# A change to a kernel

A Trainium2 kernel in Tile. Each change is traced through the code before it is run; then its result is given, and at the end why.

## The inputs

From the reference program:

~~~python
D_MODEL = 1024
BATCH = 1
SEQ = 1024
DEPTH = 2
D_MIX = D_MODEL
DN_HEADS = 4
DN_HEAD_DIM = 128
DN_WIDTH = DN_HEADS * DN_HEAD_DIM
DN_CONV = 4
CHUNK = 64
SC_WIDTH = D_MIX - DN_WIDTH
SC_GROUPS = 4
SC_GROUP_DIM = SC_WIDTH // SC_GROUPS
SC_CONV = 3
D_FF = ((8 * D_MODEL + 3 * 256 - 1) // (3 * 256)) * 256
W_IN_COLS = 4 * DN_WIDTH + 2 * DN_HEADS + 3 * SC_WIDTH
EPS = 1e-6
kernel_name = 'hybrid_gdn_shortconv_swiglu'
_drawn_inputs = setup_inputs
def setup_inputs(seed: int = 0) -> dict:
    key = jax.random.key(seed)
    ks = jax.random.split(key, 16)
    f32 = jnp.float32
    def nrm(k, shape, scale):
        return jax.random.normal(k, shape, f32) * scale
    def gain(k, shape):
        return 1.0 + 0.02 * jax.random.normal(k, shape, f32)
    x = nrm(ks[0], (BATCH, SEQ, D_MODEL), 1.0)
    norm1_g = gain(ks[1], (DEPTH, D_MODEL))
    w_in = nrm(ks[2], (DEPTH, D_MODEL, W_IN_COLS), D_MODEL ** -0.5)
    dn_conv_w = nrm(ks[3], (DEPTH, DN_CONV, 3 * DN_WIDTH), DN_CONV ** -0.5)
    dn_a_log = jnp.log(jax.random.uniform(ks[4], (DEPTH, DN_HEADS), f32, 1.0, 16.0))
    dt = jnp.exp(jax.random.uniform(ks[5], (DEPTH, DN_HEADS), f32, math.log(1e-3), math.log(1e-1)))
    dn_dt_bias = dt + jnp.log(-jnp.expm1(-dt))
    dn_norm_g = gain(ks[6], (DEPTH, DN_HEAD_DIM))
    sc_conv_w = nrm(ks[7], (DEPTH, SC_CONV, SC_WIDTH), SC_CONV ** -0.5)
    sc_norm_g = gain(ks[8], (DEPTH, SC_WIDTH))
    w_out = nrm(ks[9], (DEPTH, D_MIX, D_MODEL), D_MIX ** -0.5)
    norm2_g = gain(ks[10], (DEPTH, D_MODEL))
    ffn_w_gate = nrm(ks[11], (DEPTH, D_MODEL, D_FF), D_MODEL ** -0.5)
    ffn_w_up = nrm(ks[12], (DEPTH, D_MODEL, D_FF), D_MODEL ** -0.5)
    ffn_w_down = nrm(ks[13], (DEPTH, D_FF, D_MODEL), D_FF ** -0.5)
    final_norm_g = gain(ks[14], (D_MODEL,))
    return {'x': x, 'norm1_g': norm1_g, 'w_in': w_in, 'dn_conv_w': dn_conv_w,
            'dn_a_log': dn_a_log, 'dn_dt_bias': dn_dt_bias, 'dn_norm_g': dn_norm_g,
            'sc_conv_w': sc_conv_w, 'sc_norm_g': sc_norm_g, 'w_out': w_out,
            'norm2_g': norm2_g, 'ffn_w_gate': ffn_w_gate, 'ffn_w_up': ffn_w_up,
            'ffn_w_down': ffn_w_down, 'final_norm_g': final_norm_g}
def setup_inputs(seed=0):
    import zlib
    import numpy as np
    out = dict(_drawn_inputs(seed))
    spreads = {}
    factors = {'dn_norm_g': 5.197, 'sc_norm_g': 3.296, 'norm2_g': 3.07, 'final_norm_g': 2.871}
    for name, (base, spread) in spreads.items():
        noise = np.random.default_rng([zlib.crc32(name.encode()), seed]).standard_normal(out[name].shape)
        drawn = base * np.exp(spread * noise) if base else spread * noise
        out[name] = __import__('jax').numpy.asarray(drawn.astype(out[name].dtype))
    for name, factor in factors.items():
        out[name] = (out[name] * factor).astype(out[name].dtype)
    return out
~~~

## The kernel

This version passes the check below. Parts that the changes do not touch are left out, as marked.

~~~python
from contextlib import ExitStack
import concourse.bass as bass
import concourse.tile as tile
from concourse import mybir
from concourse.masks import make_identity
from concourse._compat import with_exitstack
F32 = mybir.dt.float32
F32R = mybir.dt.float32r
I32 = mybir.dt.int32
AF = mybir.ActivationFunctionType
ALU = mybir.AluOpType
AX = mybir.AxisListType
PSUM = bass.MemoryType.PSUM
DRAM = bass.MemoryType.DRAM
P = 128
T = 1024
D = 1024
KD = D // P
HALF = 512
NH = 4
NC = T // P
DFF = 2816
NF = DFF // P
EPS = 1e-6
BLK = 2
BASE = 32
NHB = 20
def dram_ap(t, offset, dims):
    a = t[:]
    return bass.AP(a.tensor, a.offset + offset, dims)
@with_exitstack
def tile_hybrid(ctx, tc, x, norm1_g, w_in, dn_conv_w, dn_a_log, dn_dt_bias, dn_norm_g,
                sc_conv_w, sc_norm_g, w_out, norm2_g, ffn_w_gate, ffn_w_up, ffn_w_down,
                final_norm_g, out):
    nc = tc.nc
    V, S, G, PE = nc.vector, nc.scalar, nc.gpsimd, nc.tensor
    dma = nc.sync.dma_start
    DEPTH = norm1_g.shape[0]
    const = ctx.enter_context(tc.tile_pool(name="const", bufs=1))
    ring = ctx.enter_context(tc.tile_pool(name="ring", bufs=4))
    hpool = ctx.enter_context(tc.tile_pool(name="hpool", bufs=NHB))
    sm = ctx.enter_context(tc.tile_pool(name="sm", bufs=2))
    wp = ctx.enter_context(tc.tile_pool(name="wp", bufs=1))
    pp = ctx.enter_context(tc.tile_pool(name="pp", bufs=1, space=PSUM))
    SB = {"y": 2, "th": 2, "pre": 2, "rb": 1, "x1": 2, "z": 4, "k": 5, "v": 1, "q": 5, "row": 1, "eta": 1,
          "sqp": 1, "kdec": 4, "v2": 4, "U": 4, "A": 4, "ub": 1, "yb": 1, "tb": 1, "Y": 4, "X": 1, "N": 1, "R": 1,
          "rr0": 1, "rr1": 1, "vn0": 1, "vn1": 1, "St": 6, "sqo": 1}
    PS = {"mm": 2, "fx": 1, "aux": 1, "ch0": 1, "ch1": 1, "o0": 1, "o1": 1}
    def sb(tag, name, shape=(P, HALF), dt=F32):
        return wp.tile(list(shape), dt, tag=tag, bufs=SB[tag], name=name)
    def ps_(tag, name, shape=(P, HALF)):
        return pp.tile(list(shape), F32, tag=tag, bufs=PS[tag], name=name)
    dram = ctx.enter_context(tc.tile_pool(name="dram", bufs=1, space=DRAM))
    ident = const.tile([P, P], F32, name="ident")
    make_identity(nc, ident)
    ones1 = const.tile([P, 1], F32, name="ones1")
    G.memset(ones1, 1.0)
    tri = const.tile([P, P], F32, name="tri")
    G.memset(tri, 1.0)
    G.affine_select(out=tri, in_=tri, compare_op=ALU.is_ge, fill=0.0, base=0,
                    pattern=[[1, P]], channel_multiplier=-1)
    nmask = {}
    for b in (32, 64):
        m = const.tile([P, P], F32, name=f"nmask{b}")
        G.memset(m, 0.0)
        for r in range(0, P, 2 * b):
            G.memset(m[r:r + b, r + b:r + 2 * b], -1.0)
        nmask[b] = m
    n_st1 = DEPTH * (8 + 8 + 48)
    n_st2 = DEPTH * (1 + 12 + 4)
    cst1 = const.tile([P, n_st1], F32, name="cst1")
    cst2 = const.tile([P, n_st2], F32, name="cst2")
    alog = const.tile([P, DEPTH, NH], F32, name="alog")
    dtb = const.tile([P, DEPTH, NH], F32, name="dtb")
    def c_norm1(l, k):
        return cst1[:, l * 8 + k:l * 8 + k + 1]
    def c_norm2(l, k):
        o = DEPTH * 8 + l * 8 + k
        return cst1[:, o:o + 1]
    def c_conv(l, j, c):
        o = DEPTH * 16 + l * 48 + j * 12 + c
        return cst1[:, o:o + 1]
    def c_og(l, k):
        o = l if k < 4 else DEPTH * 13 + l * 4 + (k - 4)
        return cst2[:, o:o + 1]
    def c_sconv(l, j, g):
        o = DEPTH + l * 12 + j * 4 + g
        return cst2[:, o:o + 1]
    xd = dram.tile([P, KD, T], F32, name="xd")
    od = [[dram.tile([P, HALF], F32, name=f"od{k}_{h}") for h in range(2)] for k in range(KD)]
    gd = [dram.tile([16, P], F32, name=f"gd{h}") for h in range(2)]
    USZ = 129 * 128
    ud = [dram.tile([4 * 129, 128], F32, name=f"ud{i}") for i in range(NH)]
    yd = [dram.tile([4 * 129, 128], F32, name=f"yd{i}") for i in range(NH)]
    wd = [dram.tile([4 * 129, 128], F32, name=f"wd{i}") for i in range(NH)]
    rd = [dram.tile([4, P], F32, name=f"rd{i}") for i in range(4)]
    NB = P // BASE
    def full_ap(t):
        return dram_ap(t, 0, [[128, 128], [USZ, 4], [1, 128]])
    def diag_ap(t):
        return dram_ap(t, 0, [[USZ // NB, 4 * NB], [128, BASE], [1, BASE]])
    def rsqrt(xin, shape, name, stream):
        y = sm.tile(shape, F32, tag=f"rs_y_{stream}", bufs=2, name=f"y_{name}")
        t = sm.tile(shape, F32, tag=f"rs_t_{stream}", bufs=1, name=f"t_{name}")
        h = sm.tile(shape, F32, tag=f"rs_h_{stream}", bufs=1, name=f"h_{name}")
        V.tensor_scalar(t.bitcast(I32), xin.bitcast(I32), 1, None, ALU.logical_shift_right)
        V.tensor_scalar(y.bitcast(I32), t.bitcast(I32), -1, 0x5F3759DF, ALU.mult, ALU.add)
        V.tensor_scalar(h, xin, -0.5, None, ALU.mult)
        for _ in range(3):
            V.tensor_tensor(t, y, y, ALU.mult)
            V.tensor_tensor(t, t, h, ALU.mult)
            V.scalar_tensor_tensor(y, t, 1.5, y, ALU.add, ALU.mult)
        return y
    def split_w(view, name, kd=KD, w=P):
        raw = ring.tile([P, kd, w], F32, tag="raw", bufs=3, name=f"raw_{name}")
        dma(raw, view)
        hi = ring.tile([P, kd, w], F32R, tag="whi", name=f"hi_{name}")
        lo = ring.tile([P, kd, w], F32R, tag="wlo", name=f"lo_{name}")
        S.copy(hi, raw)
        V.tensor_tensor(lo, raw, hi.bitcast(F32), ALU.subtract)
        return hi, lo
    def mm3(ps, w, m, n):
        for k in range(n):
            PE.matmul(ps, lhsT=w(k)[0], rhs=m(k)[0], start=k == 0, stop=False)
            PE.matmul(ps, lhsT=w(k)[0], rhs=m(k)[1], start=False, stop=False)
            PE.matmul(ps, lhsT=w(k)[1], rhs=m(k)[0], start=False, stop=k == n - 1)
    def hpair(name, k, half, ffn=False):
        if ffn and half == 1 and k == 2:
            t = sb("ub", f"hh_{name}_{k}", (P, 2, HALF), F32R)
            return t[:, 0, :], t[:, 1, :]
        if ffn and half == 1 and k > 2:
            return [sb(tag, f"h{p}_{name}_{k}", (P, HALF), F32R) for p, tag in (("hi", "k"), ("lo", "q"))]
        return [hpool.tile([P, HALF], F32R, tag="h", name=f"h{p}_{name}_{k}") for p in ("hi", "lo")]
    def row_r(ssq, name, stream="n"):
        m = sm.tile([P, 4], F32, tag="rr", bufs=2, name=f"rr_{name}")
        V.tensor_scalar(m, ssq, 1.0 / D, EPS, ALU.mult, ALU.add)
        y = sm.tile([P, 4], F32, tag="rowr", bufs=4, name=f"rowr_{name}")
        V.tensor_copy(y, rsqrt(m, [P, 4], name, stream))
        return y
    def make_h(xs, half, r, gain, tmp, bc, name, ffn=False):
        for c in range(4):
            PE.matmul(bc[:, c * P:(c + 1) * P], lhsT=r[:, c:c + 1].broadcast_to([P, P]), rhs=ident,
                      start=True, stop=True)
        res = []
        for k in range(KD):
            hi, lo = hpair(name, k, half, ffn)
            xk = xs(k)
            t = tmp(f"ht_{name}_{k}") if tmp else xk
            V.scalar_tensor_tensor(t, xk, gain(k), bc, ALU.mult, ALU.mult)
            S.copy(hi, t)
            (G if k % 2 else V).tensor_tensor(lo, t, hi.bitcast(F32), ALU.subtract)
            res.append((hi, lo))
        return res
    def wsl(w):
        return lambda k: (w[0][:, k, :], w[1][:, k, :])
    XT0 = ["U"] * 4 + ["row", "eta", "v", "sqp"]
    XT1 = ["Y"] * 4 + ["X", "N", "R", "sqo"]
    pre_w = {}
    def w_in_tile(l, c0, name, w=P):
        key = (l, name)
        if key not in pre_w:
            pre_w[key] = split_w(w_in[l][:, c0:c0 + w].rearrange("(k p) c -> p k c", p=P), name, w=w)
        return pre_w.pop(key)
    def w_in_early(l):
        for c0, name, w in ((2048, f"ba{l}_0", 8), (512, f"k{l}_0_0", P), (1024, f"v{l}_0_0", P)):
            pre_w[l, name] = split_w(w_in[l][:, c0:c0 + w].rearrange("(k p) c -> p k c", p=P), name, w=w)
    st1 = sb("rr0", "st1", (n_st1, P))
    st2 = sb("rr1", "st2", (n_st2, P))
    xts = []
    for c in range(4):
        xt = ring.tile([P, D], F32, tag="raw", bufs=3, name=f"xt_{c}") if c < 3 else sb("ub", f"xt_{c}", (P, D))
        dma(xt, x[0, c * P:(c + 1) * P, :])
        xts.append(xt)
    dma(st1[0:DEPTH * 8, :], norm1_g.rearrange("l (k p) -> (l k) p", p=P))
    dma(st1[DEPTH * 8:DEPTH * 16, :], norm2_g.rearrange("l (k p) -> (l k) p", p=P))
    dma(st1[DEPTH * 16:, :], dn_conv_w.rearrange("l j (c p) -> (l j c) p", p=P))
    dma(st2[0:DEPTH, :], dn_norm_g)
    dma(st2[DEPTH:DEPTH * 13, :], sc_conv_w.rearrange("l j (c p) -> (l j c) p", p=P))
    dma(st2[DEPTH * 13:, :], sc_norm_g.rearrange("l (c p) -> (l c) p", p=P))
    dma(alog, bass.AP(dn_a_log.tensor, dn_a_log.offset, [[0, P], [NH, DEPTH], [1, NH]]))
    dma(dtb, bass.AP(dn_dt_bias.tensor, dn_dt_bias.offset, [[0, P], [NH, DEPTH], [1, NH]]))
    xT0 = [sb(XT0[k], f"xT0_{k}") for k in range(KD)]
    ss = sm.tile([P, 4], F32, tag="ss0", name="ss0")
    for c, xt in enumerate(xts):
        sq = sb("yb", f"sq0_{c}", (P, D))
        S.activation(sq, xt, AF.Square, accum_out=ss[:, c:c + 1])
        for kk in range(2):
            ps = ps_(("ch0", "ch1", "o0", "o1")[(c * 2 + kk) % 4], f"xtp_{c}_{kk}", (P, 4, P))
            for k in range(4):
                PE.transpose(ps[:, k, :], xt[:, (kk * 4 + k) * P:(kk * 4 + k + 1) * P], ident)
            for k in range(4):
                (V.tensor_copy if k < 2 else S.copy)(xT0[kk * 4 + k][:, c * P:(c + 1) * P], ps[:, k, :])
    for st, cst, n in ((st1, cst1, n_st1), (st2, cst2, n_st2)):
        ps = ps_("aux", "cps")
        PE.transpose(ps[:, :n], st, ident[:n, :n])
        V.tensor_copy(cst, ps[:, :n])
    r = row_r(ss, "n1_0_0")
# ... lines 198 to 203 left out
    zero = sb("kdec", "zero", (P, 4, P))
    G.memset(zero, 0.0)
    for t in yd + wd:
        dma(full_ap(t), zero)
    rx1 = None
    for l in range(DEPTH):
        if True:
            w_l = w_in[l]
            hs = [h0, None]
            def tmp(tag, name, shape=(P, HALF)):
                return sb(tag, name, shape)
            def aux(name, shape=(P, HALF)):
                return ps_("aux", name, shape)
            def fx(name, shape=(P, HALF)):
                return ps_("fx", name, shape)
            def wcols(c0, n=P):
                return w_l[:, c0:c0 + n].rearrange("(k p) c -> p k c", p=P)
            beta = sm.tile([P, NC, NH], F32, tag="beta", name=f"beta{l}", bufs=1)
            gcum = sm.tile([P, NC, NH], F32, tag="gcum", name=f"gcum{l}", bufs=1)
            neta = sm.tile([P, NC, NH], F32, tag="neta", name=f"neta{l}", bufs=1)
            def ba(half):
                nm = f"{l}_{half}"
                wba = w_in_tile(l, 2048, f"ba{nm}", 8)
                ps = ps_("mm", f"ba_ps{nm}", (8, HALF))
                mm3(ps, wsl(wba), lambda k: hs[half][k], KD)
                rows = tmp("th", f"ba_rows{nm}", (8, HALF))
                S.copy(rows, ps)
                tp = fx(f"ba_tp{nm}", (P, 4, 8))
                for c in range(4):
                    PE.transpose(tp[:, c, :], rows[:, c * P:(c + 1) * P], ident[:8, :8])
                sh = [P, 4, NH]
                def st(tag):
                    return sm.tile(sh, F32, tag=f"ba_{tag}", bufs=1, name=f"{tag}{nm}")
                hsl4 = slice(half * 4, half * 4 + 4)
                e = st("e")
                V.tensor_scalar(e, tp[:, :, 0:NH], -87.0, None, ALU.max)
                S.activation(e, e, AF.Exp, scale=-1.0)
                V.tensor_scalar(e, e, 1.0, None, ALU.add)
                V.reciprocal(beta[:, hsl4, :], e)
                y, w, s, s2, p_ = st("y"), st("w"), st("s"), st("s2"), st("p")
                V.tensor_tensor(y, tp[:, :, NH:], dtb[:, l:l + 1, :].broadcast_to(sh), ALU.add)
                S.activation(w, y, AF.Abs)
                S.activation(w, w, AF.Exp, scale=-1.0)
                V.tensor_scalar(s, w, 2.0, None, ALU.add)
                V.reciprocal(s, s)
                V.tensor_tensor(s, s, w, ALU.mult)
                V.tensor_tensor(s2, s, s, ALU.mult)
                V.tensor_scalar(p_, s2, 2.0 / 17, 2.0 / 15, ALU.mult, ALU.add)
                for n in (13, 11, 9, 7, 5, 3, 1):
                    V.tensor_tensor(p_, p_, s2, ALU.mult)
                    V.tensor_scalar(p_, p_, 2.0 / n, None, ALU.add)
                V.tensor_tensor(p_, p_, s, ALU.mult)
                V.scalar_tensor_tensor(y, y, 0.0, p_, ALU.max, ALU.add)
                V.scalar_tensor_tensor(y, y, -1.0, alog[:, l:l + 1, :].broadcast_to(sh), ALU.mult, ALU.mult)
                gps = fx(f"gps{nm}")
                PE.matmul(gps[:, :16], lhsT=tri, rhs=y.rearrange("p c h -> p (c h)"), start=True, stop=True)
                V.tensor_copy(gcum[:, hsl4, :], gps[:, :16].rearrange("p (c h) -> p c h", h=NH))
                gtp = fx(f"gtp{nm}", (16, HALF))
                PE.transpose(gtp[:, :P], gcum[:, hsl4, :].rearrange("p c h -> p (c h)"), ident)
                grow = sm.tile([16, P], F32, tag="grow", bufs=1, name=f"grow{nm}")
                V.tensor_copy(grow, gtp[:, :P])
                dma(gd[half][:], grow)
                S.activation(neta[:, hsl4, :], gcum[:, hsl4, :], AF.Exp)
                V.tensor_scalar(neta[:, hsl4, :], neta[:, hsl4, :], -1.0, None, ALU.mult)
            def proj(w, half, name):
                ps = ps_("mm", f"ps_{name}")
                mm3(ps, wsl(w), lambda k: hs[half][k], KD)
                return ps
            halos = {}
            def halo_of(key):
                if key not in halos:
                    halos[key] = sm.tile([P, 3], F32, tag=f"halo{key}", bufs=1, name=f"halo{key}_{l}")
                return halos[key]
            def conv_silu(ps, chan, half, dst, name):
                halo = halo_of(f"c{chan}")
                pre = sb("pre", f"pre_{name}", (P, 3 + HALF))
# ... lines 280 to 293 left out
            def proj_kvq(hd, half):
                res = {}
                for ty, c0, ch in (("k", 512, 4), ("v", 1024, 8), ("q", 0, 0)):
                    nm = f"{ty}{l}_{hd}_{half}"
                    w = w_in_tile(l, c0 + hd * P, nm)
                    res[ty] = sb(ty, f"{ty}T_{nm}")
                    conv_silu(proj(w, half, nm), ch + hd, half, res[ty], nm)
                return res
            sh4 = [P, 4, P]
            def sumsq(ps, dst, nm, tag="sqp"):
                sq = tmp(tag, f"sq{nm}", sh4)
                S.activation(sq, ps, AF.Square)
                V.reduce_sum(dst, sq, axis=AX.X)
            def transposed(src, nm, bank=None):
                t = (bank or aux)(nm, sh4)
                for c in range(4):
                    PE.transpose(t[:, c, :], src[:, c * P:(c + 1) * P], ident)
                return t
            def prep(hd, half, pr):
                nm = f"{l}_{hd}_{half}"
                h4 = slice(half * 4, half * 4 + 4)
                def s4(tag):
                    return sm.tile([P, 4], F32, tag=f"d_{tag}", bufs=2, name=f"{tag}_{nm}")
                def s4k(tag):
                    return sm.tile([P, 4], F32, tag=f"d_{tag}", bufs=5, name=f"{tag}_{nm}")
# ... lines 319 to 329 left out
                for c in range(4):
                    S.activation(row[:, c, :], row[:, c, :], AF.Exp, bias=ngl[:, c:c + 1])
                sk, irk = s4("sk"), s4("irk")
                ktok = transposed(pr["k"], f"ktok_{nm}")
                kdec = sb("kdec", f"kdec_{nm}", sh4)
                S.copy(kdec, ktok)
                sumsq(kdec, sk, f"k_{nm}")
                V.tensor_scalar(sk, sk, 4 * EPS, None, ALU.add)
                rk = rsqrt(sk, [P, 4], f"rk{nm}", "k")
                V.tensor_tensor(irk, sk, rk, ALU.mult)
                c1, c2, kd = s4k("c1"), s4("c2"), s4("kd")
                V.tensor_tensor(kd, kdx, rk, ALU.mult)
                V.tensor_tensor(c1, beta[:, h4, hd], rk, ALU.mult)
                V.tensor_tensor(c2, c1, rk, ALU.mult)
                V.tensor_tensor(kdec, kdec, kd.unsqueeze(2).broadcast_to(sh4), ALU.mult)
                vtok = transposed(pr["v"], f"vtok_{nm}")
                v2 = sb("v2", f"v2_{nm}", sh4)
                V.scalar_tensor_tensor(v2, vtok, 0.5, irk.unsqueeze(2).broadcast_to(sh4), ALU.mult, ALU.mult)
                sq_, s_, s2_ = s4("sq"), s4k("s"), s4k("s2")
                qtok = transposed(pr["q"], f"qtok_{nm}")
                sumsq(qtok, sq_, f"q_{nm}")
                V.tensor_scalar(sq_, sq_, 4 * EPS, None, ALU.add)
                rq = rsqrt(sq_, [P, 4], f"rq{nm}", "q")
                V.tensor_scalar(s_, rq, 128.0 ** -0.5, None, ALU.mult)
                V.tensor_tensor(s2_, s_, s_, ALU.mult)
                U = sb("U", f"U_{nm}", sh4)
                A = sb("A", f"A_{nm}", sh4)
                for src, dst, sc in (("k", U, c2), ("q", A, rk)):
                    gp = aux(f"g{src}_{nm}", sh4)
                    for c in range(4):
                        cs = slice(c * P, (c + 1) * P)
                        PE.matmul(gp[:, c, :], lhsT=pr["k"][:, cs], rhs=pr[src][:, cs], start=True, stop=True)
                    for c in range(4):
                        V.scalar_tensor_tensor(dst[:, c, :], gp[:, c, :], sc[:, c:c + 1], row[:, c, :],
                                               ALU.mult, ALU.mult)
                G.tensor_tensor(pr["q"], pr["q"], eta.rearrange("p c i -> p (c i)"), ALU.mult)
                dma(full_ap(ud[hd]), U)
                pr.update(U=U, A=A, kdec=kdec, v2=v2, c1=c1, gl=gl, s=s_, s2=s2_)
            def invert(half, prs):
                B = BASE
                np_ = NH * 4 * NB
                ub = sb("ub", f"ub_{l}_{half}", (np_, B, B))
                yb = sb("yb", f"yb_{l}_{half}", (np_, B, B))
                tb = sb("tb", f"tb_{l}_{half}", (np_, B * B // 4))
                for hd in range(NH):
                    dma(ub[hd * 4 * NB:(hd + 1) * 4 * NB], diag_ap(ud[hd]))
                G.memset(yb, 0.0)
                G.affine_select(out=yb, in_=yb, compare_op=ALU.not_equal, fill=1.0, base=0,
                                pattern=[[1, B], [-1, B]], channel_multiplier=0)
                for j in range(B - 1):
                    r_, n = j + 1, B - 1 - j
                    t = tb[:, :r_ * n].rearrange("p (r n) -> p r n", n=n)
                    V.tensor_tensor(t, yb[:, :r_, j:j + 1].broadcast_to([np_, r_, n]),
                                    ub[:, j:j + 1, j + 1:].broadcast_to([np_, r_, n]), ALU.mult)
                    V.tensor_tensor(yb[:, :r_, j + 1:], yb[:, :r_, j + 1:], t, ALU.subtract)
                V.tensor_copy(ub, yb.rearrange("p r c -> p c r"))
                for hd in range(NH):
                    sl = slice(hd * 4 * NB, (hd + 1) * 4 * NB)
                    dma(diag_ap(wd[hd]), ub[sl])
                    dma(diag_ap(yd[hd]), yb[sl])
                for hd in range(NH):
                    nm = f"{l}_{hd}_{half}"
                    U = prs[hd]["U"]
                    Y = sb("Y", f"Y_{nm}", sh4)
                    X = sb("X", f"X_{nm}", sh4)
                    dma(X, full_ap(wd[hd]))
                    dma(Y, full_ap(yd[hd]))
                    for b in (32, 64):
                        N = sb("N", f"N{b}_{nm}", sh4)
                        G.tensor_tensor(N, U, nmask[b].unsqueeze(1).broadcast_to(sh4), ALU.mult)
                        rp = aux(f"rp{b}_{nm}", sh4)
                        for c in range(4):
                            PE.matmul(rp[:, c, :], lhsT=N[:, c, :], rhs=X[:, c, :], start=True, stop=True)
                        R = sb("R", f"R{b}_{nm}", sh4)
                        S.copy(R, rp)
                        def blk(t, o):
                            return t.rearrange("p c (m e i) -> p c m e i", e=2, i=b)[:, :, :, o, :]
                        if b < 64:
                            xp = aux(f"xp{b}_{nm}", sh4)
                            for c in range(4):
                                PE.matmul(xp[:, c, :], lhsT=Y[:, c, :], rhs=R[:, c, :], start=True, stop=True)
                            V.tensor_tensor(blk(X, 0), blk(xp, 0), blk(X, 0), ALU.add)
                        yp = aux(f"yp{b}_{nm}", sh4)
                        for c in range(4):
                            PE.matmul(yp[:, c, :], lhsT=R[:, c, :], rhs=Y[:, c, :], start=True, stop=True)
                        V.tensor_tensor(blk(Y, 1), blk(yp, 1), blk(Y, 1), ALU.add)
                    prs[hd]["Y"] = Y
            state = {}
            def chain(hd, half, pr):
                nm = f"{l}_{hd}_{half}"
                op = ps_(f"o{hd % 2}", f"op_{nm}", sh4)
                for c in range(4):
                    first = half == 0 and c == 0
                    last = half == 1 and c == 3
                    cs = slice(c * P, (c + 1) * P)
                    St = state.get(hd)
                    def chp(n):
                        return ps_(f"ch{hd % 2}", f"{n}_{nm}_{c}", (P, P))
                    if first:
                        rr = pr["v2"][:, c, :]
                    else:
                        cp = chp("kS")
                        PE.matmul(cp, lhsT=pr["k"][:, cs], rhs=St, start=True, stop=True)
                        rr = sb(f"rr{hd % 2}", f"rr_{nm}_{c}", (P, P))
                        V.scalar_tensor_tensor(rr, cp, neta[:, half * 4 + c, hd:hd + 1], pr["v2"][:, c, :],
                                               ALU.mult, ALU.add)
                    cp = chp("TR")
                    PE.matmul(cp, lhsT=pr["Y"][:, c, :], rhs=rr, start=True, stop=True)
                    vn = sb(f"vn{hd % 2}", f"vn_{nm}_{c}", (P, P))
                    V.tensor_scalar(vn, cp, pr["c1"][:, c:c + 1], None, ALU.mult)
                    if not last:
                        cp = chp("SU")
                        PE.matmul(cp, lhsT=pr["kdec"][:, c, :], rhs=vn, start=True, stop=True)
                        Sn = sb("St", f"S_{nm}_{c}", (P, P))
                        if first:
                            V.tensor_copy(Sn, cp)
                        else:
                            V.scalar_tensor_tensor(Sn, St, pr["gl"][:, c:c + 1], cp, ALU.mult, ALU.add)
                        state[hd] = Sn
                    if not first:
                        PE.matmul(op[:, c, :], lhsT=pr["q"][:, cs], rhs=St, start=True, stop=False)
                    PE.matmul(op[:, c, :], lhsT=pr["A"][:, c, :], rhs=vn, start=first, stop=True)
                mo = sm.tile([P, 4], F32, tag="d_mo", bufs=2, name=f"mo_{nm}")
                sumsq(op, mo, f"o_{nm}", "sqo")
                V.tensor_tensor(mo, mo, pr["s2"], ALU.mult)
                V.tensor_scalar(mo, mo, 1.0 / P, EPS, ALU.mult, ALU.add)
                ro = rsqrt(mo, [P, 4], f"ro{nm}", "o")
                V.scalar_tensor_tensor(mo, pr["s"], 0.5, ro, ALU.mult, ALU.mult)
                on = sb("v2", f"on_{nm}", sh4)
                V.tensor_tensor(on, op, mo.unsqueeze(2).broadcast_to(sh4), ALU.mult)
                pr["on"] = on
            def zproj(hd, half, pr):
                nm = f"z{l}_{hd}_{half}"
                w = split_w(wcols(1536 + hd * P), nm)
                ps = proj(w, half, nm)
                th = tmp("th", f"th_{nm}")
                S.activation(th, ps, AF.Tanh, scale=0.5)
                z = tmp("z", f"z_{nm}")
                V.scalar_tensor_tensor(z, th, 1.0, ps, ALU.add, ALU.mult)
                pr["z"] = z
            def gate(hd, half, pr):
                nm = f"{l}_{hd}_{half}"
                z = pr["z"]
                ot = transposed(pr["on"].rearrange("p c i -> p (c i)"), f"ot_{nm}")
                V.tensor_tensor(z, ot.rearrange("p c i -> p (c i)"), z, ALU.mult)
                dma(od[hd][half][:], z)
            def sconv(g, half):
# ... lines 477 to 483 left out
                pre = sb("pre", f"pre_{nm}", (P, 3 + HALF))
                halo = halo_of(f"s{g}")
                if half == 0:
                    G.memset(pre[:, 0:2], 0.0)
                else:
                    V.tensor_copy(pre[:, 0:2], halo[:, 0:2])
                V.tensor_tensor(pre[:, 2:2 + HALF], ps, gc, ALU.mult)
                if half == 0:
                    V.tensor_copy(halo[:, 0:2], pre[:, HALF:HALF + 2])
                y = tmp("y", f"y_{nm}")
                V.tensor_scalar(y, pre[:, 0:HALF], c_sconv(l, 0, g), None, ALU.mult)
                for j in range(1, 3):
                    V.scalar_tensor_tensor(y, pre[:, j:j + HALF], c_sconv(l, j, g), y, ALU.mult, ALU.add)
                wb = split_w(wcols(2056 + g * P), f"b{nm}")
                ps = proj(wb, half, f"b{nm}")
                V.tensor_tensor(y, ps, y, ALU.mult)
                sq = tmp("th", f"sq_{nm}")
                S.activation(sq, y, AF.Square)
                sp = fx(f"sp_{nm}")
                for c in range(4):
                    PE.matmul(sp[:, c:c + 1], lhsT=sq[:, c * P:(c + 1) * P], rhs=ones1, start=True, stop=True)
                m = sm.tile([P, 4], F32, tag="s_m", bufs=2, name=f"m_{nm}")
                V.tensor_scalar(m, sp[:, 0:4], 1.0 / P, EPS, ALU.mult, ALU.add)
                r = rsqrt(m, [P, 4], f"r_{nm}", "s")
                rp = fx(f"rt_{nm}", (4, HALF))
                PE.transpose(rp[:, :P], r, ident)
                rrow = sm.tile([4, P], F32, tag="rrow", bufs=2, name=f"rrow_{nm}")
                V.tensor_copy(rrow, rp[:, :P])
                rs = rd[(g * 2 + half) % 4]
                dma(rs[:], rrow)
                rb = tmp("rb", f"rb_{nm}")
                dma(rb, dram_ap(rs, 0, [[0, P], [1, HALF]]))
                V.tensor_tensor(y, y, rb, ALU.mult)
                dma(od[4 + g][half][:], y)
            def x_half1():
                ss = sm.tile([P, 4], F32, tag="ss0", name="ss0_1")
                s2 = sm.tile([P, 4, 2], F32, tag="ss1", bufs=1, name="ss1_1")
                for c in range(4):
                    xt = ring.tile([P, D], F32, tag="raw", bufs=3, name=f"xt1_{c}")
                    dma(xt, x[0, HALF + c * P:HALF + (c + 1) * P, :])
                    for kk in range(2):
                        sq = tmp("th", f"sq1_{c}_{kk}")
# ... lines 526 to 536 left out
                    def xs1(k):
                        t = tmp("x1", f"x1_{l}_{k}")
                        dma(t, xd[:, k, HALF:])
                        return t
# ... lines 541 to 557 left out
        if True:
            xT = [None, None]
            last_layer = l + 1 == DEPTH
            def xs(k, half, xT=xT):
                return xT[half][k]
            def accum_sq(acc, src, first, name):
                if first:
                    S.activation(acc, src, AF.Square)
                else:
                    sq = sb("th", f"sq_{name}")
                    S.activation(sq, src, AF.Square)
                    V.tensor_tensor(acc, acc, sq, ALU.add)
            def psx(name, shape=(P, HALF)):
                return ps_("fx", name, shape)
            def stats(acc, name):
                sp = psx(f"sp_{name}")
                for c in range(4):
                    PE.matmul(sp[:, c:c + 1], lhsT=acc[:, c * P:(c + 1) * P], rhs=ones1, start=True, stop=True)
                return row_r(sp[:, 0:4], name)
# ... lines 577 to 591 left out
                acc = sb("pre", f"acc2_{nm}")
# ... lines 593 to 604 left out
            def gate_up(b):
                n = min(BLK, NF - b * BLK)
                ws, hid = [], []
                for i in range(n):
                    m = b * BLK + i
                    cs = slice(m * P, (m + 1) * P)
                    ws.append((split_w(ffn_w_gate[l][:, cs].rearrange("(k p) c -> p k c", p=P), f"g{l}_{m}"),
                               split_w(ffn_w_up[l][:, cs].rearrange("(k p) c -> p k c", p=P), f"u{l}_{m}")))
                    hid.append([[sb(tag, f"f{tag}{l}_{m}", (P, HALF), F32R) for tag in tags]
                                for tags in (("kdec", "v2"), ("A", "z"))])
                order = [(half, i) for half in range(2) for i in range(n)]
                if b > 0:
                    order.sort(key=lambda t: (t[1], t[0]))
                for half, i in order:
                    nm = f"{l}_{b}_{i}_{half}"
                    pg = ps_(f"ch{cnt[0] % 2}", f"pg{nm}")
                    mm3(pg, wsl(ws[i][0]), lambda k: h2[half][k], KD)
                    sg = sb("x1", f"sg{nm}")
                    S.activation(sg, pg, AF.Silu)
                    pu = ps_(f"o{cnt[0] % 2}", f"pu{nm}")
                    cnt[0] += 1
                    mm3(pu, wsl(ws[i][1]), lambda k: h2[half][k], KD)
                    hf = sb("th", f"hf{nm}")
                    V.tensor_tensor(hf, pu, sg, ALU.mult)
                    hi, lo = hid[i][half]
                    S.copy(hi, hf)
                    V.tensor_tensor(lo, hf, hi.bitcast(F32), ALU.subtract)
                return hid
            def down(b, hid, acc):
                n = len(hid)
                wdn = [split_w(ffn_w_down[l][(b * BLK + i) * P:(b * BLK + i + 1) * P, :].rearrange(
                    "p (k c) -> p k c", c=P), f"d{l}_{b}_{i}") for i in range(n)]
                for half in range(2):
                    for d in range(KD):
                        ps = ps_(("mm", "mm", "aux")[cnt[1] % 3], f"pd{l}_{b}_{d}_{half}")
                        cnt[1] += 1
                        mm3(ps, lambda i: (wdn[i][0][:, d, :], wdn[i][1][:, d, :]),
                            lambda i: hid[i][half], n)
                        V.tensor_tensor(xs(d, half), ps, xs(d, half), ALU.add)
                        if acc is not None:
                            accum_sq(acc[half], xs(d, half), d == 0, f"1_{l}_{half}_{d}")
                    if acc is not None:
                        end(half, acc)
            def end(half, acc):
                nonlocal h0, rx1
                r = stats(acc[half], f"n1_{l + 1}_{half}")
                if not last_layer:
                    for k in range(KD):
                        dma(xd[:, k, half * HALF:(half + 1) * HALF], xs(k, half))
                    if half == 0:
                        w_in_early(l + 1)
                        h0 = make_h(lambda k: xs(k, 0), 0, r, lambda k: c_norm1(l + 1, k), lambda n: sb("y", n),
                                    psx(f"bc1_{l + 1}_0"), f"n1_{l + 1}_0")
                    else:
                        rx1 = r
                    return
                for c in range(4):
                    ts_ = slice(half * HALF + c * P, half * HALF + (c + 1) * P)
                    tl = slice(c * P, (c + 1) * P)
                    xt = ring.tile([P, D], F32, tag="raw", bufs=3, name=f"xo_{half}_{c}")
                    for kk in range(2):
                        ps = ps_(("ch0", "ch1", "o0", "o1")[(c * 2 + kk) % 4], f"fp_{half}_{c}_{kk}", (P, 4, P))
                        for k in range(4):
                            PE.transpose(ps[:, k, :], xs(kk * 4 + k, half)[:, tl], ident)
                        V.scalar_tensor_tensor(xt[:, kk * HALF:(kk + 1) * HALF], ps.rearrange("p k i -> p (k i)"),
                                               r[:, c:c + 1], fgain[:, kk * HALF:(kk + 1) * HALF], ALU.mult, ALU.mult)
                    dma(out[0, ts_, :], xt)
            acc = [sb("pre", f"acc1_{l}_{h}") for h in range(2)]
            if last_layer:
                fgain = sb("yb", "fgain", (P, D))
                dma(fgain, bass.AP(final_norm_g.tensor, final_norm_g.offset, [[0, P], [1, D]]))
            nb = (NF + BLK - 1) // BLK
            hid = gate_up(0)
            for b in range(nb):
                nxt = gate_up(b + 1) if b + 1 < nb else None
                down(b, hid, acc if b + 1 == nb else None)
                hid = nxt
_INS = ['x', 'norm1_g', 'w_in', 'dn_conv_w', 'dn_a_log', 'dn_dt_bias', 'dn_norm_g', 'sc_conv_w',
        'sc_norm_g', 'w_out', 'norm2_g', 'ffn_w_gate', 'ffn_w_up', 'ffn_w_down', 'final_norm_g']
_OUTS = [((1, 1024, 1024), 'float32')]
def kernel(**inputs):
# ... lines 686 to 692 left out
    for name in _INS:
        a = _np.ascontiguousarray(inputs[name])
        arrays[f"in_{name}_dram"] = a
        args.append(nc.dram_tensor(f"in_{name}_dram", a.shape, _mybir.dt.from_np(a.dtype), kind="ExternalInput").ap())
    for i, (shape, dtype) in enumerate(_OUTS):
        dt = _mybir.dt.from_np(_np.dtype(dtype))
        args.append(nc.dram_tensor(f"out_{i}_dram", shape, dt, kind="ExternalOutput").ap())
# ... lines 700 to 705 left out
~~~

## The check

Each version is built for the chip and then run in the instruction-level simulator with its race detector on. The run must end, and the outputs must be finite and agree with the reference within bounds. A version can fail by a data race, a semaphore race, a deadlock, NaN or inf, wrong values, a read of memory that it has not written, or a refusal by the build. The simulator fills memory that was never written with NaN and refuses most reads of bytes that still belong to an earlier tile. Tile gives a tile its slot at its first write; tiles of one tag take their slots in the order in which the code first writes them, while other ready work may be reordered; a deadlock over slots is found when the kernel is built.

## Change 1, to the kernel above

~~~diff
--- before.py
+++ after.py
@@ -43,7 +43,7 @@
     wp = ctx.enter_context(tc.tile_pool(name="wp", bufs=1))
     pp = ctx.enter_context(tc.tile_pool(name="pp", bufs=1, space=PSUM))
     SB = {"y": 2, "th": 2, "pre": 2, "rb": 1, "x1": 2, "z": 4, "k": 5, "v": 1, "q": 5, "row": 1, "eta": 1,
-          "sqp": 1, "kdec": 4, "v2": 4, "U": 4, "A": 4, "ub": 1, "yb": 1, "tb": 1, "Y": 4, "X": 1, "N": 1, "R": 1,
+          "sqp": 1, "kdec": 4, "v2": 4, "U": 4, "A": 4, "ub": 1, "yb": 1, "tb": 1, "Y": 4, "X": 1, "N": 1, "R": 2,
           "rr0": 1, "rr1": 1, "vn0": 1, "vn1": 1, "St": 6, "sqo": 1}
     PS = {"mm": 2, "fx": 1, "aux": 1, "ch0": 1, "ch1": 1, "o0": 1, "o1": 1}
     def sb(tag, name, shape=(P, HALF), dt=F32):
@@ -59,15 +59,8 @@
     G.memset(tri, 1.0)
     G.affine_select(out=tri, in_=tri, compare_op=ALU.is_ge, fill=0.0, base=0,
                     pattern=[[1, P]], channel_multiplier=-1)
-    nmask = {}
-    for b in (32, 64):
-        m = const.tile([P, P], F32, name=f"nmask{b}")
-        G.memset(m, 0.0)
-        for r in range(0, P, 2 * b):
-            G.memset(m[r:r + b, r + b:r + 2 * b], -1.0)
-        nmask[b] = m
     n_st1 = DEPTH * (8 + 8 + 48)
-    n_st2 = DEPTH * (1 + 12 + 4)
+    n_st2 = DEPTH * (1 + 12 + 4) + KD
     cst1 = const.tile([P, n_st1], F32, name="cst1")
     cst2 = const.tile([P, n_st2], F32, name="cst2")
     alog = const.tile([P, DEPTH, NH], F32, name="alog")
@@ -111,13 +104,13 @@
             V.tensor_tensor(t, t, h, ALU.mult)
             V.scalar_tensor_tensor(y, t, 1.5, y, ALU.add, ALU.mult)
         return y
-    def split_w(view, name, kd=KD, w=P):
+    def split_w(view, name, kd=KD, w=P, eng=None):
         raw = ring.tile([P, kd, w], F32, tag="raw", bufs=3, name=f"raw_{name}")
         dma(raw, view)
         hi = ring.tile([P, kd, w], F32R, tag="whi", name=f"hi_{name}")
         lo = ring.tile([P, kd, w], F32R, tag="wlo", name=f"lo_{name}")
         S.copy(hi, raw)
-        V.tensor_tensor(lo, raw, hi.bitcast(F32), ALU.subtract)
+        (eng or V).tensor_tensor(lo, raw, hi.bitcast(F32), ALU.subtract)
         return hi, lo
     def mm3(ps, w, m, n):
         for k in range(n):
@@ -154,7 +147,7 @@
     def wsl(w):
         return lambda k: (w[0][:, k, :], w[1][:, k, :])
     XT0 = ["U"] * 4 + ["row", "eta", "v", "sqp"]
-    XT1 = ["Y"] * 4 + ["X", "N", "R", "sqo"]
+    XT1 = ["Y"] * 4 + ["X", "R", "R", "sqo"]
     pre_w = {}
     def w_in_tile(l, c0, name, w=P):
         key = (l, name)
@@ -162,8 +155,14 @@
             pre_w[key] = split_w(w_in[l][:, c0:c0 + w].rearrange("(k p) c -> p k c", p=P), name, w=w)
         return pre_w.pop(key)
     def w_in_early(l):
-        for c0, name, w in ((2048, f"ba{l}_0", 8), (512, f"k{l}_0_0", P), (1024, f"v{l}_0_0", P)):
-            pre_w[l, name] = split_w(w_in[l][:, c0:c0 + w].rearrange("(k p) c -> p k c", p=P), name, w=w)
+        raw = sm.tile([P, KD, 8], F32, tag="ba_raw", bufs=1, name=f"raw_ba{l}")
+        dma(raw, w_in[l][:, 2048:2056].rearrange("(k p) c -> p k c", p=P))
+        both = sm.tile([P, KD, 16], F32R, tag="w_ba", bufs=1, name=f"w_ba{l}")
+        S.copy(both[:, :, 0:8], raw)
+        G.tensor_tensor(both[:, :, 8:16], raw, both[:, :, 0:8].bitcast(F32), ALU.subtract)
+        pre_w[l, "ba"] = both
+        for c0, name in ((512, f"k{l}_0_0"), (1024, f"v{l}_0_0")):
+            pre_w[l, name] = split_w(w_in[l][:, c0:c0 + P].rearrange("(k p) c -> p k c", p=P), name, eng=G)
     st1 = sb("rr0", "st1", (n_st1, P))
     st2 = sb("rr1", "st2", (n_st2, P))
     xts = []
@@ -176,7 +175,8 @@
     dma(st1[DEPTH * 16:, :], dn_conv_w.rearrange("l j (c p) -> (l j c) p", p=P))
     dma(st2[0:DEPTH, :], dn_norm_g)
     dma(st2[DEPTH:DEPTH * 13, :], sc_conv_w.rearrange("l j (c p) -> (l j c) p", p=P))
-    dma(st2[DEPTH * 13:, :], sc_norm_g.rearrange("l (c p) -> (l c) p", p=P))
+    dma(st2[DEPTH * 13:DEPTH * 17, :], sc_norm_g.rearrange("l (c p) -> (l c) p", p=P))
+    dma(st2[DEPTH * 17:, :], final_norm_g.rearrange("(k p) -> k p", p=P))
     dma(alog, bass.AP(dn_a_log.tensor, dn_a_log.offset, [[0, P], [NH, DEPTH], [1, NH]]))
     dma(dtb, bass.AP(dn_dt_bias.tensor, dn_dt_bias.offset, [[0, P], [NH, DEPTH], [1, NH]]))
     xT0 = [sb(XT0[k], f"xT0_{k}") for k in range(KD)]
@@ -221,16 +221,25 @@
             beta = sm.tile([P, NC, NH], F32, tag="beta", name=f"beta{l}", bufs=1)
             gcum = sm.tile([P, NC, NH], F32, tag="gcum", name=f"gcum{l}", bufs=1)
             neta = sm.tile([P, NC, NH], F32, tag="neta", name=f"neta{l}", bufs=1)
+            ba_w = [None]
             def ba(half):
                 nm = f"{l}_{half}"
-                wba = w_in_tile(l, 2048, f"ba{nm}", 8)
-                ps = ps_("mm", f"ba_ps{nm}", (8, HALF))
-                mm3(ps, wsl(wba), lambda k: hs[half][k], KD)
-                rows = tmp("th", f"ba_rows{nm}", (8, HALF))
+                if half == 0:
+                    ba_w[0] = pre_w.pop((l, "ba"))
+                wba = ba_w[0]
+                ps = ps_("mm", f"ba_ps{nm}", (16, HALF))
+                for k in range(KD):
+                    for p in range(2):
+                        PE.matmul(ps, lhsT=wba[:, k, :], rhs=hs[half][k][p], start=k + p == 0, stop=k + p == KD)
+                rows = tmp("th", f"ba_rows{nm}", (16, HALF))
                 S.copy(rows, ps)
-                tp = fx(f"ba_tp{nm}", (P, 4, 8))
+                tp2 = fx(f"ba_tp{nm}", (P, 4, 16))
                 for c in range(4):
-                    PE.transpose(tp[:, c, :], rows[:, c * P:(c + 1) * P], ident[:8, :8])
+                    PE.transpose(tp2[:, c, :], rows[:, c * P:(c + 1) * P], ident[:16, :16])
+                tph = sm.tile([P, 4, 8], F32, tag="ba_tph", bufs=1, name=f"ba_tph{nm}")
+                tp = sm.tile([P, 4, 8], F32, tag="ba_tp", bufs=1, name=f"ba_tps{nm}")
+                V.tensor_copy(tph, tp2[:, :, 8:16])
+                V.tensor_tensor(tp, tp2[:, :, 0:8], tph, ALU.add)
                 sh = [P, 4, NH]
                 def st(tag):
                     return sm.tile(sh, F32, tag=f"ba_{tag}", bufs=1, name=f"{tag}{nm}")
@@ -342,9 +351,6 @@
                 V.tensor_tensor(c1, beta[:, h4, hd], rk, ALU.mult)
                 V.tensor_tensor(c2, c1, rk, ALU.mult)
                 V.tensor_tensor(kdec, kdec, kd.unsqueeze(2).broadcast_to(sh4), ALU.mult)
-                vtok = transposed(pr["v"], f"vtok_{nm}")
-                v2 = sb("v2", f"v2_{nm}", sh4)
-                V.scalar_tensor_tensor(v2, vtok, 0.5, irk.unsqueeze(2).broadcast_to(sh4), ALU.mult, ALU.mult)
                 sq_, s_, s2_ = s4("sq"), s4k("s"), s4k("s2")
                 qtok = transposed(pr["q"], f"qtok_{nm}")
                 sumsq(qtok, sq_, f"q_{nm}")
@@ -352,6 +358,9 @@
                 rq = rsqrt(sq_, [P, 4], f"rq{nm}", "q")
                 V.tensor_scalar(s_, rq, 128.0 ** -0.5, None, ALU.mult)
                 V.tensor_tensor(s2_, s_, s_, ALU.mult)
+                vtok = transposed(pr["v"], f"vtok_{nm}")
+                v2 = sb("v2", f"v2_{nm}", sh4)
+                V.scalar_tensor_tensor(v2, vtok, 0.5, irk.unsqueeze(2).broadcast_to(sh4), ALU.mult, ALU.mult)
                 U = sb("U", f"U_{nm}", sh4)
                 A = sb("A", f"A_{nm}", sh4)
                 for src, dst, sc in (("k", U, c2), ("q", A, rk)):
@@ -391,28 +400,37 @@
                     nm = f"{l}_{hd}_{half}"
                     U = prs[hd]["U"]
                     Y = sb("Y", f"Y_{nm}", sh4)
-                    X = sb("X", f"X_{nm}", sh4)
-                    dma(X, full_ap(wd[hd]))
+                    X = sb("X", f"X_{nm}", (P, 4, 64))
+                    dma(X[0:64], dram_ap(wd[hd], 0, [[128, 64], [USZ, 4], [1, 64]]))
+                    dma(X[64:96, :, 0:32], dram_ap(wd[hd], 64 * 129, [[128, 32], [USZ, 4], [1, 32]]))
                     dma(Y, full_ap(yd[hd]))
-                    for b in (32, 64):
-                        N = sb("N", f"N{b}_{nm}", sh4)
-                        G.tensor_tensor(N, U, nmask[b].unsqueeze(1).broadcast_to(sh4), ALU.mult)
-                        rp = aux(f"rp{b}_{nm}", sh4)
-                        for c in range(4):
-                            PE.matmul(rp[:, c, :], lhsT=N[:, c, :], rhs=X[:, c, :], start=True, stop=True)
-                        R = sb("R", f"R{b}_{nm}", sh4)
-                        S.copy(R, rp)
-                        def blk(t, o):
-                            return t.rearrange("p c (m e i) -> p c m e i", e=2, i=b)[:, :, :, o, :]
-                        if b < 64:
-                            xp = aux(f"xp{b}_{nm}", sh4)
-                            for c in range(4):
-                                PE.matmul(xp[:, c, :], lhsT=Y[:, c, :], rhs=R[:, c, :], start=True, stop=True)
-                            V.tensor_tensor(blk(X, 0), blk(xp, 0), blk(X, 0), ALU.add)
-                        yp = aux(f"yp{b}_{nm}", sh4)
-                        for c in range(4):
-                            PE.matmul(yp[:, c, :], lhsT=R[:, c, :], rhs=Y[:, c, :], start=True, stop=True)
-                        V.tensor_tensor(blk(Y, 1), blk(yp, 1), blk(Y, 1), ALU.add)
+                    rp = aux(f"rp32_{nm}", (P, 4, 32))
+                    for c in range(4):
+                        for o in (0, 64):
+                            i0, i1 = slice(o, o + 32), slice(o + 32, o + 64)
+                            PE.matmul(rp[i1, c, :], lhsT=U[i0, c, i1], rhs=X[i0, c, 0:32], start=True, stop=True)
+                    R = sb("R", f"R32_{nm}", (P, 4, 32))
+                    for o in (32, 96):
+                        S.activation(R[o:o + 32], rp[o:o + 32], AF.Copy, scale=-1.0)
+                    yp = aux(f"yp32_{nm}", (P, 2, 4, 32))
+                    for c in range(4):
+                        for o in (0, 64):
+                            i0, i1 = slice(o, o + 32), slice(o + 32, o + 64)
+                            PE.matmul(yp[i0, 0, c, :], lhsT=R[i1, c, :], rhs=Y[i1, c, i1], start=True, stop=True)
+                        PE.matmul(yp[32:64, 1, c, :], lhsT=Y[32:64, c, 32:64], rhs=R[32:64, c, :],
+                                  start=True, stop=True)
+                    V.tensor_copy(X[32:64, :, 0:32], yp[32:64, 1, :, :])
+                    for o in (0, 64):
+                        V.tensor_copy(Y[o:o + 32, :, o + 32:o + 64], yp[o:o + 32, 0, :, :])
+                    rp = aux(f"rp64_{nm}", (P, 4, 64))
+                    for c in range(4):
+                        PE.matmul(rp[64:, c, :], lhsT=U[0:64, c, 64:], rhs=X[0:64, c, :], start=True, stop=True)
+                    R = sb("R", f"R64_{nm}", (P, 4, 64))
+                    S.activation(R[64:], rp[64:], AF.Copy, scale=-1.0)
+                    yp = aux(f"yp64_{nm}", (P, 4, 64))
+                    for c in range(4):
+                        PE.matmul(yp[0:64, c, :], lhsT=R[64:, c, :], rhs=Y[64:, c, 64:], start=True, stop=True)
+                    V.tensor_copy(Y[0:64, :, 64:], yp[0:64])
                     prs[hd]["Y"] = Y
             state = {}
             def chain(hd, half, pr):
@@ -497,13 +515,9 @@
                 wb = split_w(wcols(2056 + g * P), f"b{nm}")
                 ps = proj(wb, half, f"b{nm}")
                 V.tensor_tensor(y, ps, y, ALU.mult)
-                sq = tmp("th", f"sq_{nm}")
-                S.activation(sq, y, AF.Square)
-                sp = fx(f"sp_{nm}")
-                for c in range(4):
-                    PE.matmul(sp[:, c:c + 1], lhsT=sq[:, c * P:(c + 1) * P], rhs=ones1, start=True, stop=True)
                 m = sm.tile([P, 4], F32, tag="s_m", bufs=2, name=f"m_{nm}")
-                V.tensor_scalar(m, sp[:, 0:4], 1.0 / P, EPS, ALU.mult, ALU.add)
+                sumsq(transposed(y, f"sp_{nm}", fx), m, f"_{nm}", "th")
+                V.tensor_scalar(m, m, 1.0 / P, EPS, ALU.mult, ALU.add)
                 r = rsqrt(m, [P, 4], f"r_{nm}", "s")
                 rp = fx(f"rt_{nm}", (4, HALF))
                 PE.transpose(rp[:, :P], r, ident)
@@ -643,6 +657,10 @@
                         V.tensor_tensor(xs(d, half), ps, xs(d, half), ALU.add)
                         if acc is not None:
                             accum_sq(acc[half], xs(d, half), d == 0, f"1_{l}_{half}_{d}")
+                            if last_layer:
+                                t = sb(("k", "q")[d % 2], f"xg_{half}_{d}")
+                                S.activation(t, xs(d, half), AF.Copy, scale=cst2[:, DEPTH * 17 + d:DEPTH * 17 + d + 1])
+                                xg[half].append(t)
                     if acc is not None:
                         end(half, acc)
             def end(half, acc):
@@ -665,14 +683,15 @@
                     for kk in range(2):
                         ps = ps_(("ch0", "ch1", "o0", "o1")[(c * 2 + kk) % 4], f"fp_{half}_{c}_{kk}", (P, 4, P))
                         for k in range(4):
-                            PE.transpose(ps[:, k, :], xs(kk * 4 + k, half)[:, tl], ident)
-                        V.scalar_tensor_tensor(xt[:, kk * HALF:(kk + 1) * HALF], ps.rearrange("p k i -> p (k i)"),
-                                               r[:, c:c + 1], fgain[:, kk * HALF:(kk + 1) * HALF], ALU.mult, ALU.mult)
+                            PE.transpose(ps[:, k, :], xg[half][kk * 4 + k][:, tl], ident)
+                        xo, pf = xt[:, kk * HALF:(kk + 1) * HALF], ps.rearrange("p k i -> p (k i)")
+                        if kk:
+                            S.activation(xo, pf, AF.Copy, scale=r[:, c:c + 1])
+                        else:
+                            V.tensor_scalar(xo, pf, r[:, c:c + 1], None, ALU.mult)
                     dma(out[0, ts_, :], xt)
             acc = [sb("pre", f"acc1_{l}_{h}") for h in range(2)]
-            if last_layer:
-                fgain = sb("yb", "fgain", (P, D))
-                dma(fgain, bass.AP(final_norm_g.tensor, final_norm_g.offset, [[0, P], [1, D]]))
+            xg = [[], []]
             nb = (NF + BLK - 1) // BLK
             hid = gate_up(0)
             for b in range(nb):
~~~

### Trace

1. Diff, in order.
   - Tag "R" goes from 1 to 2 slots.
   - The `nmask` tiles go; `n_st2` grows by KD to 42.
   - `split_w` takes `eng`; `XT1` names "R" twice instead of "N","R".
   - `w_in_early` makes `ba_raw` and `w_ba` in `sm`, and k/v splits on G.
   - st2 gains 8 rows of `final_norm_g`.
   - `ba` uses one 16-column stationary operand, with new tiles `ba_tph` and `ba_tp`.
   - `prep` moves vtok/v2 after the q statistics.
   - `invert` works on 32- and 64-row blocks: X is (P,4,64), with banks aux rp32, yp32, rp64, yp64.
   - `sconv` uses `sumsq(transposed(y, ..., fx))`.
   - `down` makes scaled copies `xg` in tags k/q; `end` transposes those; `fgain` goes.

2. Space. Two nmask tiles give back 1024 bytes a partition. `ba_raw` takes 256, `w_ba` 512, and `ba_tph` and `ba_tp` 128 each, which is 1024. cst2 grows from 136 to 168 bytes, one 32-byte step after padding. N's 2 KiB slot moves to R, and X keeps its 2 KiB because `XT1` still puts an (P, HALF) tile there. Net growth is about 32 bytes; the total cannot be formed from the printed lines.

3. cst2. The sc_norm rows are now 26..33 (`DEPTH * 13:DEPTH * 17`) and the final gain rows 34..41. `PE.transpose(ps[:, :n], st, ident[:n, :n])` runs with n = 42, so column 34+d holds `final_norm_g[d*128+p]`. `c_og` with k≥4 ends at 26+4+3 = 33, so nothing overlaps.

4. `w_in_early` and `ba`. Is (l,"ba") present at `pre_w.pop`? For layer 1, `end(0)` calls `w_in_early(l + 1)`. For layer 0 the call would lie in left-out lines 198 to 203; the printed lines do not settle it.
   `both[:, :, 0:8]` is written by S and `8:16` by G, all in SBUF. The loop starts at k+p = 0, only k=0,p=0, and stops at k+p = 8, only k=7,p=1. Rows 0-7 hold hi·(hi+lo) and rows 8-15 hold lo·(hi+lo); their sum is the full product.
   The transposes use ident 16×16 and fill tp2 (P,4,16). `V.tensor_tensor(tp, tp2[:, :, 0:8], tph, ALU.add)` has one PSUM input, within the Trainium skill's PSUM page limit of one. Later reads `0:NH` and `NH:` of an 8-wide tp are both 4 wide.
   Half 1 reuses `ba_w[0]`, which lives on; layer 1's `w_ba` is first written in layer 0's FFN, after both uses.

5. Ring. `w_in_early` now takes two of four whi/wlo slots where it took three. With the last block's two wdn pairs that makes four, so nothing must wait for a later release.

6. `prep`. aux is a single bank: ktok, qtok, vtok, then the two gp tiles, each read before the next is written. `pr["v"]` is released a little later, still inside the same call and with no new v tile between. irk is read later from a two-slot tag, with one allocation per call. Nothing circular arises.

7. `invert`, loads. A diagonal block in DRAM starts at USZ/4 = 4128 = 32·129 elements. `dram_ap(wd[hd], 64 * 129, ...)` is block (2,2), landing at X[64:96, :, 0:32]. X[0:64] takes the upper-left 64×64, whose off-diagonal parts are the initial zeros, because `wd` is otherwise written only through `diag_ap`. X[96:] and X[64:96, :, 32:64] are never written; are they read? The first products read X[i0, c, 0:32] with i0 = 0:32 and 64:96, and the 64 step reads X[0:64]. Neither touches them.

8. First products, c=0. For o=0: U[0:32, 32:64]ᵀ·X[0:32, 0:32] goes to rp[32:64]. For o=64: U[64:96, 96:128]ᵀ·X[64:96, 0:32] goes to rp[96:128]. Starts 0/32/64/96 are legal tile positions on the TensorE page. Only those two partition ranges are read, each into R with scale -1, which replaces the negative mask.
   c=3 is the same, at columns 96..127 of the bank.

9. Could row tiles collide? rp32 is written by row tile 0 into quadrant 1 and row tile 2 into quadrant 3, in one bank with no wait. The Trainium skill's PSUM page quotes the vendor that different row tiles must not access one bank at once, yet the measured collision there is per bank × quadrant, and different quadrants of one bank are separate RAMs.
   In yp32: quadrant 0 gets row tile 1 (R[32:64]), quadrant 2 gets row tile 3 (R[96:128]), and quadrant 1 gets row tile 1 (Y[32:64]). No quadrant is fed by two row tiles. By the measured rule this is clear; under a strict whole-bank reading it would be a conflict. It stays the main doubt.
   Each matmul has start=True and stop=True on its own, so cleared bits cost no partial sum.

10. Results of the 32 step. yp[i0,0] = Rᵀ·Y[i1,i1] is the old odd-column update, where Y held zero, so a copy equals the old add. yp[32:64,1] = Y[32:64,32:64]ᵀ·R[32:64] is the old xp block for X[32:64, 0:32], previously zero. All c columns are written before the copies. The old xp update for rows 96: is dropped; the 64 step never reads it.

11. The 64 step. rp[64:] = U[0:64,64:]ᵀ·X[0:64], R = -rp, and yp[0:64] = Rᵀ·Y[64:, 64:], whose corner [64:96, 96:128] was filled by the o=64 copy. `V.tensor_copy(Y[0:64, :, 64:], yp[0:64])` fills a zero region. Same values as before. R32 and R64 use the two R slots; the `XT1` tiles hold eight distinct slots: Y×4, X, R×2, sqo.

12. `sconv`. The transposed y lies in fx as (token, c, channel); Square goes to a "th" tile and `reduce_sum` over X gives m [P,4], the channel sums that ones1 gave. The fx tile is read before rt needs the bank. The in-place `V.tensor_scalar(m, m, ...)` follows on V, with Tile tracking it. Its first lines are left out but untouched.

13. `xg` slots. h2[1] holds five k and five q tiles; their last readers are in `gate_up(nb-1)`, written before `down(nb-1)`. Half 0 takes four of each. Half 1 takes the fifth, then needs half 0's slots, freed by the transposes of `end(0)`, which precede half 1 in the code. No cycle forms. `accum_sq` still reads the unscaled xs, so r is right, and gain before the transpose equals gain after it. ACTIVATE accepts a per-partition scale operand by the ScalarE page, and `xo` is written whole, one half by V and one by S.

14. Weighing. Arithmetic, slots and written-before-read all hold on the printed lines. The riskiest new access is the pair of row tiles into one aux bank in rp32/yp32; `rp[i1, c, :]` and `yp[i0, 0, c, :]` keep each row tile in its own quadrants. Behind it stand partition-96 operands at the builder and the unseen layer-0 call. The forecast is a pass.

Verdict before the run: it passes the check (chance of passing: 71 in 100).

### Result

The version passed the check.

## Why change 1 passed

A near version deadlocked:

~~~text
DeadlockException: Deadlock detected!
Tile yb_0_1_3901 (needed by I-3907, InstMemset from kernel.py::385) is waiting for a slot of tag 'yb' of pool 'wp' (bufs=1); all of that tag's slots are held by yb_0_0_1509.
Tile w0_0_383 (needed by I-388, InstActivation from kernel.py::254) is waiting for a slot of tag 'ba_w' of pool 'sm' (bufs=1); all of that tag's slots are held by w_ba0_259.
Tile gq_0_0_0_646 (needed by I-647, InstMatmult from kernel.py::370) is waiting for a slot of tag 'aux' of pool 'pp' (bufs=1); all of that tag's slots are held by gk_0_0_0_637.
[cut]
~~~

From that version to this one:

~~~diff
--- before.py
+++ after.py
@@ -158,5 +158,5 @@
         raw = sm.tile([P, KD, 8], F32, tag="ba_raw", bufs=1, name=f"raw_ba{l}")
         dma(raw, w_in[l][:, 2048:2056].rearrange("(k p) c -> p k c", p=P))
-        both = sm.tile([P, KD, 16], F32R, tag="ba_w", bufs=1, name=f"w_ba{l}")
+        both = sm.tile([P, KD, 16], F32R, tag="w_ba", bufs=1, name=f"w_ba{l}")
         S.copy(both[:, :, 0:8], raw)
         G.tensor_tensor(both[:, :, 8:16], raw, both[:, :, 0:8].bitcast(F32), ALU.subtract)
~~~

The easiest place to break was the new long-lived tile of the beta/gate weights. `both` is made in `w_in_early`, kept in `ba_w[0]`, and read by `PE.matmul(ps, lhsT=wba[:, k, :], ...)` in both `ba(0)` and `ba(1)`. It therefore holds its one slot across the whole of `ba(0)`.

Inside `ba(0)`, `st(tag)` builds tags as `f"ba_{tag}"` with `bufs=1`, so `st("w")` takes tag `ba_w` of the same pool `sm`. This version names the long tile `tag="w_ba"`, which none of `ba_e`, `ba_y`, `ba_w`, `ba_s`, `ba_s2`, `ba_p` equals.

The near version said `tag="ba_w"`. Its message shows the result: `w0_0_383`, needed by InstActivation I-388 (`S.activation(w, y, AF.Abs)`), waits for tag `ba_w`, held by `w_ba0_259`. That holder is freed only after `ba(1)`, whose matmuls likely stand behind half 0's `gps` matmul, which needs `w`. The waits on `yb` and `aux` are likely consequences.

The deciding rule, that one tag's tiles share its slots, is shown by the code's `bufs=1` and the message.

The trace in hindsight. The forecast was right. Step 4 came nearest to the deciding place: it noted that half 1 reuses `ba_w[0]`, "which lives on", but never compared the tile's tag with those that `st` builds, so the real risk was left open. 

Step 4 left the layer-0 call of `w_in_early`, in left-out lines, open. The pass settles it, and the near message's `w_ba0_259` shows that tile being made for layer 0. Step 14's doubt about partition-96 operands at the builder is settled too. Step 9's doubt about two row tiles in one bank is settled for the checker only; on a chip it is not run.

To carry over. When a change adds a single-slot tile that stays live across a function, compare its tag with every tag in that pool, including those built by f-strings inside that function.
